# A change to a kernel

A Trainium2 kernel in raw Bass. Each change is traced through the code before it is run; then its result is given, and at the end why.

## The inputs

From the reference program:

~~~python
D_MODEL = 1024
BATCH = 1
SEQ = 256
DEPTH = 1
GLA_HEADS = 4
GLA_DK = D_MODEL // 2
GLA_DV = D_MODEL
GLA_GATE_RANK = 16
GLA_TAU = 16.0
GLA_CHUNK = 64
DSA_HEADS = 8
DSA_HEAD_DIM = 128
DSA_LATENT = 256
IDX_HEADS = 8
IDX_DIM = 64
DSA_TOPK = 256
Q_BLOCK = 128
PEER_HEADS = 8
PEER_NKEYS = 128
PEER_NEXPERTS = PEER_NKEYS * PEER_NKEYS
PEER_DKEY = 256
PEER_TOPK = 16
PEER_TOKEN_BLOCK = 128
NORM_EPS = 1e-6
IN_SIZES = (GLA_DK, GLA_DK, GLA_DV, GLA_DV, GLA_GATE_RANK,
            DSA_HEADS * DSA_HEAD_DIM, DSA_LATENT, IDX_HEADS * IDX_DIM, IDX_DIM, IDX_HEADS,
            D_MODEL, D_MODEL)
IN_TOTAL = sum(IN_SIZES)
PLE_DIM = 256
D_CONF = D_MODEL // 2
D_SC = D_MODEL // 2
N_GROUPS_CONF = 8
N_GROUPS_SC = 8
CONF_KERNEL = 31
SC_KERNEL = 3
FFN_KERNEL = 3
D_FF = 2816
EPS = 1e-6
W_IN_COLS = 2 * D_CONF + 3 * D_SC + 2 * D_MODEL
_drawn_inputs = setup_inputs
def setup_inputs(seed=0):
    out = dict(first_inputs(seed))
    for name, value in second_inputs(seed + 1).items():
        if name != "x":
            out[name + "_2"] = value
    return out
def setup_inputs(seed=0):
    import zlib
    import numpy as np
    out = dict(_drawn_inputs(seed))
    spreads = {}
    factors = {'gla_b_gate': 7.207,
     'gla_norm_g': 3.852,
     'dsa_kv_norm_g': 3.141,
     'b_gate_2': 8.0,
     'conv_a_b_2': 4.56,
     'ln_a_g_2': 3.478,
     'ln_a_b_2': 8.0,
     'conv_f_b_2': 6.11,
     'g_ple_2': 24.142}
    for name, (base, spread) in spreads.items():
        noise = np.random.default_rng([zlib.crc32(name.encode()), seed]).standard_normal(out[name].shape)
        drawn = base * np.exp(spread * noise) if base else spread * noise
        out[name] = __import__('jax').numpy.asarray(drawn.astype(out[name].dtype))
    for name, factor in factors.items():
        out[name] = (out[name] * factor).astype(out[name].dtype)
    return out
~~~

## The kernel

This version passes the check below. Parts that the changes do not touch are left out, as marked.

~~~python
from contextlib import ExitStack
import concourse.bass as bass
from concourse import mybir
F32 = mybir.dt.float32
U32 = mybir.dt.uint32
F32R = mybir.dt.float32r
ALU = mybir.AluOpType
ACT = mybir.ActivationFunctionType
X = mybir.AxisListType.X
P = 128
T = 256
NT = T // P
D = 1024
KD = D // P
# ... lines 15 to 21 left out
AH, LAT, IH, TOPK = 8, 256, 8, 64
# ... lines 23 to 47 left out
def work_table():
    chunks, blocks, at = [], [], {}
    def chunk(key, name, kt, col, n, k0=0):
        at[key] = len(chunks)
        chunks.append((key, name, kt, k0, col, n))
    def block(key, engine, c=None):
# ... lines 54 to 101 left out
CHUNKS, BLOCKS = work_table()
# ... lines 103 to 113 left out
    at, last, before = [], {}, []
    for n, (key, _, _) in enumerate(BLOCKS):
        if key[0] == "pq":
            b = key[1] % 3
        elif n < FIRST_B:
            b = n % BANKS
        elif key[0] == "pg":
            b = 4 + key[1] % 4
        else:
            b = (4, 5, 6, 7, 0, 1)[(n - FIRST_B) % 6]
        at.append(b)
        before.append(last.get(b))
        last[b] = n
    return at, before
BANK_OF, BANK_BEFORE = banks()
HALVES = [("n1", KD), ("ba", 1), ("bb", 1), ("wo", KD), ("n2", KD), ("z", KD), ("o", KD), ("up", KD), ("pg", KD)]
NORMS = ["kv", "n2", "nff", "np", "nl"]
def halves(stage, k=0):
    names = [name for name, _ in HALVES]
    return sum(n for _, n in HALVES[:names.index(stage)]) + k + 1
def norm_count(tag):
    return NORMS.index(tag) + 1
def chunk_of(n):
    return BLOCKS[n][2]
def split_count(c, k=KD - 1):
    n = PARTED.index(c)
# ... lines 140 to 146 stand in the diff
        def S(name):
            if name not in made:
                made[name] = ctx.enter_context(nc.semaphore(name))
            return made[name]
        def sb(name, shape, dt=F32):
            return ctx.enter_context(nc.sbuf_tensor(name, shape, dt))
        ps = ctx.enter_context(nc.psum_tensor("ps", [P, 8, 512], F32))
        BK = [ps[:, b, :] for b in range(8)]
        epsc, csil, mod, iota16 = sb("epsc", [P, 2]), sb("csil", [P, KD]), sb("mod", [P, KD]), sb("iota16", [P, EK])
        topu = sb("topu", [P, 2, EK], U32)
        ciu = sb("ciu", [P, 3, EK], U32)
        rowid = sb("rowid", [P, 2, EK], U32)
        adaT = sb("adaT", [P, 48])
        sb("to_line", [P, 8])
        ident, ones = sb("ident", [P, P]), sb("ones", [P, P])
        negdist = sb("negdist", [P, NT, T])
        vec = sb("vec", [P, 4, P])
        keyT = sb("keyT", [P, 2, P])
        xT = sb("xT", [P, KD, T])
        with ExitStack() as over:
            x2_lo = over.enter_context(nc.sbuf_tensor("x2_lo", [P, KD, T + 2], F32R))
        sq = sb("sq", [P, KD, T])
        stat = sb("stat", [P, 2, T])
        SIZE = 28352
        LINE, ASIDE = 64, 16
# ... lines 172 to 189 left out
        def view(*dims):
            n = 1
            for d in dims:
                n *= d
            a = flat_at(at[0], n)
            at[0] += n
            if len(dims) == 2:
                a = a.rearrange("p (a b) -> p a b", b=dims[1])
            if len(dims) == 3:
                a = a.rearrange("p (a b c) -> p a b c", b=dims[1], c=dims[2])
            if len(dims) == 4:
                a = a.rearrange("p (a b c d) -> p a b c d", b=dims[1], c=dims[2], d=dims[3])
            return a
# ... lines 203 to 213 left out
        x2_hi = alias("x2_hi", a_hT - KD * (T + 2) - 48, KD, T + 2)
        e_raw, e_hi = again(a_ring, RAW, HALF), alias("e_hi", a_ring + RAW * HALF, 3, HALF)
        e_lo = alias("e_lo", a_ring, RAW, HALF)
        at[0] = 0
        a_qk = at[0]
        gq, gk = view(GH, T), view(GH, T)
        a_gv = at[0]
        gv = view(NT, D)
        dqT, kvT = view(AH, T), view(2, T)
        a_o = at[0]
        iqT, ikT, low, _ = view(4, T), view(2, T), view(T), view(T)
        a_gr = at[0]
        gr = view(KD, T)
        a_r1 = at[0]
        la, cum, ediff, ework = (view(GH * T) for _ in range(4))
        a_kend = at[0]
        kendT = view(2 * GH, P)
        attn = view(2 * GH, P)
        a_gT = at[0]
        gT = view(KD, T)
        wgate = again(a_gT, 512)
        at[0] = a_gT + KD * T
        wuv = view(AH, 2, P)
        ada_slot = view(2, D)
# ... lines 238 to 250 stand in the diff
        ada_slots = [again(0, 2, D), again(a_gv, 2, D), again(a_gr, 2, D), ada_slot]
        oT = again(a_o, KD, T)
        dsaT = again(a_qk, AH, T)
        comb = again(a_gv, KD, T)
        state = again(a_r1, 3, GH, DV)
        za = again(a_r1, KD, T)
# ... lines 257 to 262 stand in the diff
        at[0] = 0
        h2tok = view(NT, D)
        cur = view(2 * NKEY)
        cur2 = view(2 * NKEY)
        cand = view(EK, EK)
        cand2 = view(EK, EK)
        oneh = cand2
        top = view(2, EK)
        topi = view(2, EK)
        best = view(EK)
        ci = view(2, EK)
        pick = view(2, EK)
        expb = view(EK)
        gst = view(4)
        dots = view(2, EK)
        soft = view(2, EK)
        gel = view(2, EK)
        amul = view(2, EK)
        assert at[0] <= 2 * D + 1536
        qs = again(2 * D + 1536, 4, T + 2)
        at[0] += LINE - 8 + ASIDE
        s_all = view(NT * EH + 2, 2 * NKEY)
        a_raw = at[0]
        a_diag = a_raw + 8 * 2 * D
# ... lines 287 to 355 left out
        def _(sp):
            def load_ada(i):
                slot = i % 4 if i < ADA_FIRST else 3
                before = i - 4 if i < ADA_FIRST else i - 1
                if before >= 0:
                    sp.wait_ge(S("ada_dot"), 2 * before + 2)
                sp.dma_start(ada_slots[slot].rearrange("p a b -> p (a b)"), w["ada_w"][ADA_ORDER[i]]
                             ).then_inc(S(f"ada_in{slot}"), 16)
            def load_early(n):
                _, name, kt, _, at_w, nn = CHUNKS[n]
                if n >= RAW:
                    sp.wait_ge(S("product"), last_product(n - RAW) + 1)
                sp.dma_start(e_raw[:, n % RAW, 0:kt * nn], w[name][at_w // HALF, :, 0:kt * nn]).then_inc(arrival(n)[0], 16)
            def load(n):
                key, name, kt, k0, c0, nn = CHUNKS[n]
                r = n - FIRST_C
                if r < SLOTS:
                    sp.wait_ge(S("v_used"), (N_HEAD - 1) * EK + 2 * r + 2)
                    if r == 0:
                        sp.wait_ge(S(f"rows_in{PAIRS - 1}"), 32 * (N_HEAD - 1) + 16)
                        for q in range(4):
                            sp.dma_start(quarter(raw[:, 0, :], q), quarter(w[name][c0], q)).then_inc(arrival_first(q)[0], 16)
                        return
                    if r:
                        sp.wait_ge(S("last_row"), LAST_ROW)
                elif CHUNKS[n - SLOTS][0][0] == "down" and CHUNKS[n - SLOTS][0][2] == 0:
                    sp.wait_ge(S("down_half"), CHUNKS[n - SLOTS][0][1] + 1)
                else:
                    sp.wait_ge(S("product"), last_product(n - SLOTS) + 1)
                sp.dma_start(raw[:, r % SLOTS, 0:kt * nn], w[name][c0]).then_inc(arrival(n)[0], 16)
            load_ada(0)
            load_ada(1)
            sp.dma_start(xT[:, :, :], w["x_t"]).then_inc(S("x_in"), 16)
            sp.dma_start(vec[:, 0, :], w["vectors"][:, 0, :]).then_inc(S("vec_in"), 16)
            load_ada(2)
            load_ada(3)
            load_early(0)
            for i in range(4, ADA_START):
                load_ada(i)
            for n in range(1, FIRST_C):
                load_early(n)
                key = CHUNKS[n][0]
                for i in ADA_AFTER.get(n, ()):
# ... lines 399 to 406 stand in the diff
                load(n)
                if n == CHUNK_AT[("z", 5)]:
                    sp.wait_ge(S("nm_added"), 1)
                    sp.dma_start(pleT, w["ple_t"].rearrange("(k p) t -> p k t", p=P)).then_inc(S("p_in"), 16)
            for i in range(2):
                sp.wait_ge(S("out_cp"), i + 1)
                sp.dma_start(out[0, 0:P, i * 512:(i + 1) * 512], otok[:, 0, i * 512:(i + 1) * 512]
                             ).then_inc(S("stored"), 16)
            for i in range(2):
                sp.wait_ge(S("out_cp_v"), i + 1)
                sp.dma_start(out[0, P:T, i * 512:(i + 1) * 512], otok[:, 1, i * 512:(i + 1) * 512]
                             ).then_inc(S("stored"), 16)
            sp.wait_ge(S("stored"), 16 * 4)
        @block.gpsimd
        def _(pool):
            n_chain = [0]
            def link(ins, name=None):
                if name is None:
                    n_chain[0] += 1
                    ins.then_inc(S("pool_step"), 1)
                    pool.wait_ge(S("pool_step"), n_chain[0])
                else:
                    ins.then_inc(S(name), 1)
            link(pool.memset(ident[:, :], 0.0))
            link(pool.affine_select(out=ident[:, :], in_=ident[:, :], compare_op=ALU.not_equal, fill=1.0, base=0,
                                    pattern=[[-1, P]], channel_multiplier=1), "ident")
# ... lines 433 to 482 left out
        def _(pe):
            done = [0]
            def begin(key):
# ... lines 486 to 500 left out
                _, _, kt, _, _, nn = CHUNKS[c]
                whole = raw[:, (c - FIRST_C) % SLOTS, 0:kt * nn]
                return BK[BANK_OF[n]], whole.rearrange("p (k n) -> p k n", n=nn)
            def product(key, rhs, c0, m=P, kt=KD, ready=None):
                bank, wt = begin(key)
                for k in range(kt):
                    if ready:
                        pe.wait_ge(S(ready), k + 1)
                    mm = pe.matmul(bank[0:m, 0:T], wt[:, k, c0:c0 + m], rhs[:, k, :], start=k == 0, stop=k == kt - 1)
# ... lines 510 to 548 left out
            def products(name, rhs, c0, kt=KD, ready=None):
                for b in range(8):
                    product((name, b), rhs, c0(b), kt=kt, ready=ready if b == 0 else None)
# ... lines 552 to 596 left out
            def plain(name, b):
                product_parted((name, b), n_hi, n_lo)
            for b in range(2):
                index(2 * b)
                index(2 * b + 1)
                plain("kv", b)
                if b == 0:
                    pe.wait_ge(S("taken_A"), taken_by("A", BLOCK_AT[("low", 0)]))
                    for t in range(NT):
                        mm = pe.transpose(BK[7][:, t * IH:(t + 1) * IH], low[32:32 + IH, t * P:(t + 1) * P],
                                          ident[32:32 + IH, 32:32 + IH])
                    mm.then_inc(S("iw_mm"), 1)
            for b in range(6):
                index(4 + 2 * b)
                index(5 + 2 * b)
                plain("dq", b)
                if b == 3:
                    sum_all("kv_sq", "norm_ss", 2, pr, 6)
            for b in range(6, 8):
                plain("dq", b)
            pe.wait_ge(S("rel"), NT * IH)
            pe.wait_ge(S("small_in"), 48)
            for h in range(GH):
                mm = pe.matmul(BK[4 + h // 2][:, (h % 2) * T:(h % 2 + 1) * T], wgate[0:16, h * P:(h + 1) * P],
                               low[0:16, :], start=True, stop=True)
# ... lines 622 to 641 stand in the diff
                mm.then_inc(S("kend_mm"), 1)
                plain("gr", i)
            for i in range(2):
                pe.wait_ge(S("kendT"), i + 1)
                for j in range(4 * i, 4 * i + 4):
                    h, t = j // 2, j % 2
                    mm = pe.matmul(BK[6 + i][:, (j % 4) * P:(j % 4 + 1) * P], gk[:, h, t * P:(t + 1) * P],
                                   gq[:, h, t * P:(t + 1) * P], start=True, stop=True)
                mm.then_inc(S("attn_mm"), 1)
                plain("gr", 2 + i)
            pe.wait_ge(S("attn_cp"), 1)
            for n in range(3):
                t, half = n // 2, slice((n % 2) * CH, (n % 2 + 1) * CH)
                if n:
                    pe.wait_ge(S("state"), n)
                for h in range(GH):
                    mm = pe.matmul(BK[6 + h // 2][:, (h % 2) * DV:(h % 2 + 1) * DV], kendT[half, 2 * h + t, :],
                                   gv[half, t, h * DV:(h + 1) * DV], start=True, stop=True)
                mm.then_inc(S("update_mm"), 1)
                plain("gr", 4 + n)
            pe.wait_ge(S("state"), 3)
            pe.wait_ge(S("attn_ready"), 1)
            for h in range(GH):
                if h == 2:
                    plain("gr", 7)
                if h >= 2:
                    pe.wait_ge(S("o_cp"), h - 1)
                for b in range(2):
                    for t in range(NT):
                        o = BK[6 + h % 2][:, b * T + t * P:b * T + (t + 1) * P]
                        mm = pe.matmul(o, gv[:, t, h * DV + b * P:h * DV + (b + 1) * P], attn[:, 2 * h + t, :],
                                       start=True, stop=False, skip_group_check=True)
                        for n in (2 * t, 2 * t + 1):
                            if n:
                                c = (n % 2) * CH
                                mm = pe.matmul(o[:, c:c + CH], state[:, n - 1, h, b * P:(b + 1) * P],
# ... lines 678 to 719 stand in the diff
                if h:
                    head_mix(h - 1)
                plain(name, 2 * h % 8)
                if h == 0:
                    pe.wait_ge(S("o_sq"), GH)
                    for i in range(GH):
                        for b in range(2):
# ... lines 727 to 736 stand in the diff
                head_turn(h)
            pe.wait_ge(S("x_lo"), halves("ba"))
            for b in range(8):
# ... lines 740 to 747 stand in the diff
            abreast("wo", 2, m_hi, m_lo, "wo")
            for b in range(2, 8):
                product_parted(("wo", b), m_hi, m_lo)
            def head_scores(h):
                if h == 0:
                    pe.wait_ge(S("norm_std"), norm_count("n2"))
                if h >= 2:
                    pe.wait_ge(S("scores"), NT * (h - 1))
                pe.wait_ge(S("taken_A"), taken_by("A", BLOCK_AT[("pq", 2 * h + 1)]))
                q = [qs[:, (2 * h + half) % 4, :] for half in range(2)]
                for half in range(2):
                    mm = pe.matmul(BK[3][:, (2 * (h % 2) + half) * P:(2 * (h % 2) + half + 1) * P],
                                   q[half][:, T:T + 1].broadcast_to([P, P]), keyT[:, half, :], start=True, stop=True)
                mm.then_inc(S("score_mm"), 1)
                for t in range(NT):
                    for half in range(2):
                        mm = pe.matmul(BK[4 + h % 2][:, (2 * t + half) * P:(2 * t + half + 1) * P],
                                       q[half][:, t * P:(t + 1) * P], keyT[:, half, :], start=True, stop=True)
                mm.then_inc(S("score_mm"), 1)
            def turn_h2(i):
                pe.wait_ge(S("h2"), 4 * (i % 2) + 4)
                for k in range(4 * (i % 2), 4 * (i % 2) + 4):
                    mm = pe.transpose(BK[6 + i % 2][:, (k % 4) * P:(k % 4 + 1) * P],
                                      hT[:, k, (i // 2) * P:(i // 2 + 1) * P], ident[:, :])
                mm.then_inc(S("h2_mm"), 1)
# ... lines 773 to 786 left out
            def turn_experts(t):
                for b in range(2):
                    pe.wait_ge(S("experts"), 2 * t + b + 1)
                    for k in range(4 * b, 4 * b + 4):
                        mm = pe.transpose(BK[2 * t + b][:, (k % 4) * P:(k % 4 + 1) * P],
                                          pacc[:, t, k * P:(k + 1) * P], ident[:, :])
# ... lines 793 to 843 left out
            products("yb", sT, lambda b: b * P, kt=CC)
# ... lines 845 to 851 left out
            for b in range(8):
                product(("pl", b), pleT, b * P, kt=2)
            products("ya", acc, lambda b: b * P, kt=CC, ready="branch_a")
# ... lines 855 to 885 left out
            def turn_out(k):
                pe.wait_ge(S("x5g"), k + 1)
                for t in range(NT):
                    mm = pe.transpose(BK[2 * t + k // 4][:, (k % 4) * P:(k % 4 + 1) * P],
                                      x5g[:, k, t * P:(t + 1) * P], ident[:, :])
                mm.then_inc(S("out_mm"), 1)
            abreast("pg", 4, h_hi, h_lo, "pg", between=lambda: sum_two("np"), after=4)
# ... lines 893 to 912 left out
        def _(act):
            n_of = {}
            def link(ins, name="act_step"):
                n_of[name] = n_of.get(name, 0) + 1
                ins.then_inc(S(name), 1)
                act.wait_ge(S(name), n_of[name])
            taken = [0]
            def take(key, out, func=ACT.Copy, m=slice(0, P), n=T, **kw):
# ... lines 921 to 926 left out
            def part():
# ... lines 928 to 936 left out
                act.activation(hi, whole, ACT.Copy).then_inc(S("w_hi"), 1)
            def part_first():
# ... lines 939 to 942 left out
                for q in range(4):
                    act.wait_ge(*arrival_first(q))
                    act.activation(quarter(hi, q), quarter(whole, q), ACT.Copy).then_inc(S("w_hi"), 1)
            def hi_of_x(k, gain):
                act.activation(h_hi[:, k, :], xT[:, k, :], ACT.Copy, scale=gain).then_inc(S("x_hi"), 1)
# ... lines 948 to 967 left out
            for k in range(KD):
                ins = act.activation(hT[:, k, :], hT[:, k, :], ACT.Copy, scale=mod[:, k:k + 1])
# ... lines 970 to 978 left out
            act.dma_start(keyT[:, :, :], w["keys"]).then_inc(S("small_in"), 16)
            act.dma_start(wgate[0:16, :], w["gla_w_gate_up"][0]).then_inc(S("small_in"), 16)
# ... lines 981 to 994 left out
            act.activation(ikT[0:64, 0, :], BK[BANK_OF[BLOCK_AT[("ik", 0)]]][0:64, 0:T], ACT.Copy)
# ... lines 996 to 998 left out
            for b in range(2):
                relu(2 * b)
                relu(2 * b + 1)
                take(("kv", b), kvT[:, b, :])
                if b == 0:
                    act.wait_ge(S("iw_mm"), 1)
                    act.activation(iw.rearrange("p a b -> p (a b)"), BK[7][:, 0:NT * IH], ACT.Copy, scale=IH ** -0.5
                                   ).then_inc(S("iw_cp"), 1)
            act.wait_ge(S("taken_A"), taken[0])
            act.activation(pr[:, :, :], kvT[:, :, :], ACT.Square).then_inc(S("kv_sq"), 1)
            for b in range(6):
# ... lines 1010 to 1013 left out
                take(("dq", b), dqT[:, b, :])
            act.wait_ge(S("norm_ss"), norm_count("kv"))
            inverse_root(stat[:, 1, :], BK[6][:, 0:T], LAT, "norm_std")
            part()
            for b in range(6, 8):
                take(("dq", b), dqT[:, b, :])
# ... lines 1020 to 1054 left out
            for i in range(2):
                act.wait_ge(S("kend_mm"), i + 1)
                act.activation(kendT[:, 4 * i:4 * i + 4, :].rearrange("p a b -> p (a b)"), BK[6 + i],
                               ACT.Copy).then_inc(S("kendT"), 1)
                gate_r(i)
            part()
            for i in range(2):
                act.wait_ge(S("attn_mm"), i + 1)
                if i == 0:
                    act.wait_ge(S("pool_consts"), 1)
                src = BK[6 + i].rearrange("p (a b) -> p a b", b=P)
                for c in range(2):
                    half = slice(c * CH, (c + 1) * CH)
                    ins = act.activation(attn[half, 4 * i:4 * i + 4, half], src[half, :, half], ACT.Copy)
                if i == 0:
                    gate_r(2)
            ins.then_inc(S("attn_cp"), 1)
            gate_r(3)
            part()
            gate_r(4)
            gate_r(5)
            part()
            gate_r(6)
            for h in range(GH):
                if h == 2:
                    gate_r(7)
                act.wait_ge(S("o_mm"), h + 1)
                act.activation(oT[:, 2 * h:2 * h + 2, :].rearrange("p a b -> p (a b)"), BK[6 + h % 2],
# ... lines 1083 to 1101 stand in the diff
                                         bias=sm[:, 2 + t:3 + t], accum_out=sm[:, 4 + t:5 + t])
                ins.then_inc(S("p_exp"), 1)
                take((name, b0), gate[:, b0, :])
                if h == 0:
                    act.wait_ge(S("o_ss"), 1)
                    for i in range(2):
                        ins = act.activation(ostd[:, i * 512:(i + 1) * 512], BK[6 + i], ACT.Ln, scale=1.0 / DV,
                                             bias=epsc[:, 0:1])
# ... lines 1110 to 1123 stand in the diff
            act.activation(zb[:, :, :], zb[:, :, :], ACT.Sigmoid).then_inc(S("gates"), 1)
            act.wait_ge(S("dsa_cp"), AH)
            act.activation(d_hi[:, :, :], dsaT[:, :, :], ACT.Copy).then_inc(S("x_hi"), 1)
            part()
            part()
            part()
            for b in range(8):
                if b in (0, 1, 3, 5):
                    part()
                act.wait_ge(S("comb"), b + 1)
                act.activation(m_hi[:, b, :], comb[:, b, :], ACT.Copy).then_inc(S("x_hi"), 1)
            def soften(g):
                act.wait_ge(S("best"), g + 1)
                act.sem_inc(S("tick"), 1)
                act.activation(expb, best, ACT.Exp, bias=gst[:, 0:1], accum_out=gst[:, 1:2]).then_inc(S("best_exp"), 1)
            part()
            act.wait_ge(S("ada_sum"), 4)
            act.activation(x2_hi[:, :, T:T + 2], adaT[:, 24:32].rearrange("p (a b) -> p a b", b=1).broadcast_to([P, KD, 2]),
                           ACT.Copy)
            for k in range(KD):
                if k in (0, 4, 6):
                    part()
                act.wait_ge(S("taken_V"), taken_by("V", BLOCK_AT[("wo", k)]))
                act.activation(x2_hi[:, k, 0:T], xT[:, k, :], ACT.Copy, scale=mod[:, k:k + 1]).then_inc(S("x_hi"), 1)
                act.activation(hT[:, k, :], xT[:, k, :], ACT.Square).then_inc(S("n2_sq"), 1)
# ... lines 1149 to 1157 left out
            def copy_shifted(h):
# ... lines 1159 to 1162 left out
                act.activation(shifted[:, at:at + 2 * NKEY], BK[3][:, at:at + 2 * NKEY], ACT.Copy).then_inc(S("shifted"), 1)
# ... lines 1164 to 1167 left out
            def copy_h2(i):
                act.wait_ge(S("h2_mm"), i + 1)
                act.activation(h2tok[:, i // 2, (i % 2) * 512:(i % 2 + 1) * 512], BK[6 + i % 2],
                               ACT.Copy).then_inc(S("h2tok"), 1)
# ... lines 1172 to 1187 left out
            def weigh(g, p, even):
# ... lines 1189 to 1193 left out
                for j in (2 * p, 2 * p + 1):
                    act.activation(amul[:, even, j:j + 1], gel[:, even, j:j + 1], ACT.Copy, scale=soft[:, even, j:j + 1]
                                   ).then_inc(S("act_head"), 1)
                for j in (2 * p, 2 * p + 1):
                    act.wait_ge(S("act_head"), 2 + j % 2)
                    act.activation(diag[:, j, :], ident[:, :], ACT.Copy,
                                   scale=amul[:, even, j:j + 1]).then_inc(S("diag"), 1)
                act.sem_inc(S("act_head"), -3)
            def weigh_one(g, j, even):
# ... lines 1203 to 1205 left out
                act.activation(amul[:, even, j:j + 1], gel[:, even, j:j + 1], ACT.Copy, scale=soft[:, even, j:j + 1]
                               ).then_inc(S("act_head"), 1)
                act.wait_ge(S("act_head"), 2)
                act.activation(diag[:, j, :], ident[:, :], ACT.Copy, scale=amul[:, even, j:j + 1]).then_inc(S("diag"), 1)
                act.sem_inc(S("act_head"), -2)
            def weigh_last(g, j, even):
# ... lines 1212 to 1214 left out
                act.activation(amul[:, even, j:j + 1], gel[:, even, j:j + 1], ACT.Copy, scale=soft[:, even, j:j + 1]
# ... lines 1216 to 1221 left out
            def copy_experts(t, b):
                act.wait_ge(S("v_used"), EK * EH)
                act.activation(pacc[:, t, b * 512:(b + 1) * 512], BK[4 + 2 * t + b], ACT.Copy).then_inc(S("experts"), 1)
# ... lines 1225 to 1274 left out
            for i in range(2):
                for n in range(PE_TAPS):
                    tap = CK - PE_TAPS + n
                    act.activation(tap_diag[:, i * PE_TAPS + n, :], ident[:, :], ACT.Copy,
# ... lines 1279 to 1284 left out
            for b in range(CC):
                act.activation(sT[:, b, :], cpad[:, b, 0:T], ACT.Copy, scale=col("conv_b_w_2", b)).then_inc(S("act_conv"), 1)
# ... lines 1287 to 1317 left out
            for k in range(KD):
                act.wait_ge(S("comb2"), k + 1)
                act.activation(c_hi[:, k, :], comb2[:, k, :], ACT.Copy).then_inc(S("x_hi"), 1)
# ... lines 1321 to 1335 left out
            def part_f(b):
                act.wait_ge(S("taken_V"), taken_by("V", BLOCK_AT[("up", 4 * (b // 2) + 2 + b % 2)]))
                act.activation(f_hi[:, b, :], fT(b), ACT.Copy).then_inc(S("f_hi"), 1)
# ... lines 1339 to 1351 left out
            for d in range(8):
                if d >= 2 and d % 2 == 0:
                    for k in (d - 2, d - 1):
                        after_residual("down", "np", col("g_ple_2", k), k)
                if parted[0] < len(PARTED) - 1:
                    part()
            for k in (6, 7):
                after_residual("down", "np", col("g_ple_2", k), k)
# ... lines 1360 to 1362 left out
            late_root("np")
# ... lines 1364 to 1367 left out
            def ready_out(k):
                act.wait_ge(S("x5"), k + 1)
                act.activation(sq[:, k, :], xT[:, k, :], ACT.Square).then_inc(S("nl_sq"), 1)
                if k < KD - 1:
                    act.activation(x5g[:, k, :], xT[:, k, :], ACT.Copy, scale=col("g_final_2", k)).then_inc(S("x5g"), 1)
# ... lines 1373 to 1383 left out
            for i in range(2):
                act.activation(otok[:, 0, i * 512:(i + 1) * 512], BK[i], ACT.Copy, scale=csil[:, 0:1]
                               ).then_inc(S("out_cp"), 1)
        @block.vector
        def _(v):
            n_of = {}
            def link(ins, name="vec_step"):
                n_of[name] = n_of.get(name, 0) + 1
                ins.then_inc(S(name), 1)
                v.wait_ge(S(name), n_of[name])
# ... lines 1394 to 1477 left out
            index_pair(0)
            rest()
            index_pair(1)
            ada(11)
            index_pair(2)
            rest()
            index_pair(3)
            ada(12)
            index_pair(4)
            rest()
            index_pair(5)
            ada(13)
            index_pair(6)
            rest()
            top_rounds(0, 3)
            index_pair(7)
            rest()
            top_rounds(0, 3)
            v.wait_ge(S("norm_std"), norm_count("kv"))
            for k in range(2):
                ins = stt(kvT[:, k, :], kvT[:, k, :], col("dsa_kv_norm_g", k), stat[:, 1, :])
            link(ins, "kv_h")
            top_rounds(0, 2)
            picked(0)
# ... lines 1502 to 1509 stand in the diff
            picked(1)
            rest()
            v.wait_ge(S("gate_ln"), 1)
            v.wait_ge(S("pool_consts"), 1)
            link(v.tensor_scalar(la, la, 0.0, None, ALU.min))
            link(v.tensor_tensor(la, la, cum, ALU.subtract))
            for h in range(GH):
                ins = v.tensor_tensor_scan(cum[:, h * T:(h + 1) * T], scanmask, la[:, h * T:(h + 1) * T], 0.0,
                                           ALU.mult, ALU.add)
            link(ins)
            by_chunk = [a.rearrange("p (n c) -> p n c", c=CH) for a in (cum, ediff, ework)]
            link(v.tensor_tensor(by_chunk[1], by_chunk[0][:, :, CH - 1:CH].broadcast_to([P, 4 * GH, CH]), by_chunk[0],
                                 ALU.subtract), "gate_sum")
            rest()
            rest()
            v.wait_ge(S("gate_exp"), 1)
            v.wait_ge(S("taken_A"), taken_by("A", BLOCK_AT[("gk", 3)]))
            flat = lambda a: a.rearrange("p a b -> p (a b)")
            v.tensor_copy(decay.rearrange("p (n c) -> p n c", c=1), by_chunk[2][:, :, CH - 1:CH])
            stt(flat(gq), flat(gq), DK ** -0.5, ework)
            v.tensor_tensor(ediff, flat(gk), ediff, ALU.mult)
            link(v.tensor_tensor(flat(gk), flat(gk), la, ALU.mult), "gla_in")
            rest()
            ada(14)
            rest()
            rest()
            ada(15)
            rest()
            rest()
            for n in range(3):
                v.wait_ge(S("update_mm"), n + 1)
                for h in range(GH):
                    u = BK[6 + h // 2][:, (h % 2) * DV:(h % 2 + 1) * DV]
                    if n == 0:
                        ins = v.tensor_copy(state[:, 0, h, :], u)
                    else:
                        ins = stt(state[:, n, h, :], state[:, n - 1, h, :], decay[:, 4 * h + n:4 * h + n + 1], u,
                                  ALU.mult, ALU.add)
                link(ins, "state")
                if n == 0:
                    rest()
                    ada(16)
            rest()
            ada(17)
            ada(18)
            v.wait_ge(S("madd_ready"), NT)
            def masked(h):
                for t in range(NT):
                    nk = P * (t + 1)
                    ins = stt(rel[:, t, 0:nk], negdist[:, t, 0:nk], 2.0 ** -(h + 1), madd[:, t, 0:nk], ALU.mult, ALU.add)
# ... lines 1560 to 1566 stand in the diff
                for t in range(NT):
                    nk = P * (t + 1)
                    ins = stt(pr[:, t, 0:nk], BK[5][:, t * P:t * P + nk], P ** -0.5, rel[:, t, 0:nk], ALU.mult, ALU.add)
                link(ins)
                for t in range(NT):
                    ins = v.tensor_reduce(sm[:, t:t + 1], pr[:, t, 0:P * (t + 1)], X, ALU.max)
                link(ins)
                link(v.tensor_scalar(sm[:, 2:4], sm[:, 0:2], -1.0, None, ALU.mult), "logits")
                rest()
                v.wait_ge(S("p_exp"), h + 1)
                link(v.reciprocal(sm[:, 6:8], sm[:, 4:6]))
                for t in range(NT):
                    nk = P * (t + 1)
                    ins = v.tensor_scalar(pr[:, t, 0:nk], pr[:, t, 0:nk], sm[:, 6 + t:7 + t], None, ALU.mult)
                link(ins, "p_ready")
                if h + 1 < AH:
                    masked(h + 1)
                if h:
                    head_copy(h - 1)
                if h >= 3:
                    ada(16 + h)
                if h == 1:
                    v.wait_ge(S("o_std"), 1)
                    for b in range(8):
                        ins = stt(oT[:, b, :], oT[:, b, :], col("gla_norm_g", b), ostd[:, (b // 2) * T:(b // 2 + 1) * T])
# ... lines 1592 to 1600 left out
            head_copy(AH - 1)
            ada_done(16, 48, ADA_HALVES)
            v.wait_ge(S("gates"), 1)
            for b in range(8):
                if b in (2, 4, 6):
                    rest()
                if b == 5:
                    v.wait_ge(S("x_hi"), halves("bb"))
                    v.tensor_tensor(d_lo[:, :, :], dsaT[:, :, :], d_hi[:, :, :].bitcast(F32), ALU.subtract
# ... lines 1610 to 2010 left out
            for d in range(8):
# ... lines 2012 to 2014 left out
                if d == 6:
                    for k in (4, 5):
                        lo_of_x("pg", k, col("g_ple_2", k))
                    gather_squares("np", "np_sq", 1)
                    gather_squares("np", "np_sq", 2)
# ... lines 2020 to 2028 left out
            gather_squares("np", "np_sq", 3)
# ... lines 2030 to 2051 left out
def layouts(inputs, np):
    def tiled(t):
        return np.transpose(t.reshape(-1, P, t.shape[1]), (1, 0, 2)).reshape(P, -1)
    def chunks(a, *pieces):
        out = []
        for piece in pieces:
            out.append(tiled(np.concatenate([a[:, c0:c1] for c0, c1 in piece], axis=1)))
        return np.ascontiguousarray(np.stack(out))
    def even(a, n):
        return chunks(a, *[[(c, c + n)] for c in range(0, a.shape[1], n)])
    def row(name):
        return np.asarray(inputs[name])[0]
    w_in, ada = row("w_in"), row("w_ada")
    at = {"iq": O_IQ, "kv": O_KV, "dq": O_DQ, "gq": O_GQ, "gk": O_GK, "gv": O_GV, "gr": O_GR, "za": O_ZA, "zb": O_ZB}
    more = {"ba": row("w_branch_a"), "bb": row("w_branch_b"), "wo": row("w_out"), "pq": row("peer_w_q")}
    early = np.zeros((len(EARLY), P, HALF), np.float32)
    for n, (name, j) in enumerate(EARLY):
        if name == "ik":
            t = np.zeros((D, N_IK), np.float32)
            for c0, at_c, n_c in ((O_IK, 0, 64), (O_IK, 64, 64), (O_LOW, 128, 16), (O_IW, IW_COL, IH)):
                t[:, at_c:at_c + n_c] = w_in[:, c0:c0 + n_c]
        elif name in at:
            t = w_in[:, at[name] + 256 * j:at[name] + 256 * (j + 1)]
        else:
            t = more[name][:, 256 * j:256 * (j + 1)]
        early[n, :, 0:KD * t.shape[1]] = tiled(t)
    ada_w = np.transpose(np.transpose(ada).reshape(ADA_HALVES, 2, P, D), (0, 2, 1, 3)).reshape(ADA_HALVES, P, 2 * D)
    vectors = np.zeros((P, 4, P), np.float32)
    for name, t, r, n in ROWS:
# ... lines 2081 to 2086 stand in the diff
    order += [[(c, c + 512)] for c in (1536, 2048, 1024, 3584, 4096, 2560, 3072)]
# ... lines 2088 to 2094 stand in the diff
            "down_w": np.ascontiguousarray(np.concatenate(lower)), "pg_w": even(row("w_ple_gate_2"), 512),
            "pl_w": even(row("w_ple_2"), D),
            "ple_t": np.ascontiguousarray(np.transpose(np.asarray(inputs["p_2"])[0, 0])),
            "experts": np.concatenate([row("peer_u"), row("peer_v")], axis=1)}
def kernel(**inputs):
    import numpy as np
    import concourse.bacc as bacc
    from concourse.bass_utils import run_bass_kernel_spmd
    nc = bacc.Bacc("TRN2", target_bir_lowering=False, num_devices=1)
    arrays, w = {}, {}
    given = {name: np.ascontiguousarray(inputs[name]) for name in INPUTS}
    given.update(layouts(inputs, np))
    for name, a in given.items():
        arrays["in_" + name] = a
        w[name] = nc.dram_tensor("in_" + name, a.shape, mybir.dt.from_np(a.dtype), kind="ExternalInput").ap()
    out = nc.dram_tensor("out_0", (1, T, D), F32, kind="ExternalOutput").ap()
    two_blocks(nc, w, out)
    r = run_bass_kernel_spmd(nc, [arrays], core_ids=[0])
    return r.results[0]["out_0"]
~~~

## The check

Each version is built for the chip and then run in the instruction-level simulator with its race detector on. The run must end, and the outputs must be finite and agree with the reference within bounds. A version can fail by a data race, a semaphore race, a deadlock, NaN or inf, wrong values, a read of memory that it has not written, or a refusal by the build. The simulator fills memory that was never written with NaN and refuses most reads of bytes that still belong to an earlier tile.

## Change 1, to the kernel above

~~~diff
--- before.py
+++ after.py
@@ -140,7 +140,7 @@
     if n < PARTED_EARLY:
         return n + 1
     return n + 1 + (k // 2 if n == PARTED_EARLY else KD // 2 - 1)
-INPUTS = ["dsa_w_uk", "dsa_w_uv", "gla_w_gate_up"]
+INPUTS = ["dsa_w_uv", "gla_w_gate_up"]
 def two_blocks(nc, w, out):
     with ExitStack() as ctx:
         made = {}
@@ -238,13 +238,12 @@
         c_all = view(D)
         scanmask = view(T)
         decay = view(GH * 4)
-        ckv_tok = view(NT, LAT)
         madd = view(NT, T)
         score, work = view(T), view(T)
         m8 = view(8)
         rel, pr = view(2, T), view(2, T)
         pT = view(3, P)
-        qlat, olat = view(2, T), view(2, T)
+        headkv = view(2, 2 * T)
         sm = view(8)
         iw = view(NT, IH)
         assert at[0] <= SIZE, at[0]
@@ -257,6 +256,7 @@
         zb = again(a_kend, KD, T)
         ostd = again(a_r1 + KD * T, GH * T)
         wuk = sq[:, :, :]
+        wuk_h = wuk.rearrange("p a b -> p (a b)").rearrange("p (h b d) -> p h b d", b=2, d=P)
         g_hi, g_lo = alias("g_hi", a_gr, KD, T), alias("g_lo", a_gT, KD, T)
         d_hi, d_lo = alias("d_hi", a_o, KD, T), alias("d_lo", a_qk, KD, T)
         m_hi, m_lo = alias("m_hi", a_gr, KD, T), alias("m_lo", a_gv, KD, T)
@@ -399,8 +399,7 @@
                     load_ada(i)
                 if key == ("dq", 1):
                     sp.wait_ge(S("n1_ss"), KD)
-                    sp.dma_start(wuk.rearrange("p a b -> p (a b)").rearrange("p (h c) -> p h c", c=LAT),
-                                 w["dsa_w_uk"][0].rearrange("h d c -> d h c")).then_inc(S("dsa_in"), 16)
+                    sp.dma_start(wuk, w["wuk_t"]).then_inc(S("dsa_in"), 16)
                 if key == ("dq", 3):
                     sp.dma_start(wuv, w["dsa_w_uv"][0].rearrange("h (b c) d -> c h b d", c=P)).then_inc(S("dsa_in"), 16)
             for n in range(FIRST_C, len(CHUNKS)):
@@ -622,20 +621,12 @@
             mm.then_inc(S("gate_mm"), 1)
             for b in range(4):
                 plain("gq", b)
-                if b == 0:
-                    pe.wait_ge(S("kv_h"), 1)
-                    for t in range(NT):
-                        for i in range(2):
-                            mm = pe.transpose(BK[7][:, t * LAT + i * P:t * LAT + (i + 1) * P],
-                                              kvT[:, i, t * P:(t + 1) * P], ident[:, :])
-                    mm.then_inc(S("ckv_mm"), 1)
             for b in range(4):
                 plain("gk", b)
             for j in range(4):
                 for t in range(NT):
                     product_tok(("gv", j, t), t, 0, 256)
             pe.wait_ge(S("gla_in"), 1)
-            pe.wait_ge(S("ckv_tok"), 1)
             for i in range(2):
                 for j in range(4 * i, 4 * i + 4):
                     mm = pe.transpose(BK[6 + i][:, (j % 4) * P:(j % 4 + 1) * P], ediff[:, j * P:(j + 1) * P], ident[:, :])
@@ -678,42 +669,38 @@
                                                gq[:, h, t * P + c:t * P + c + CH], start=False, stop=n % 2 == 1,
                                                skip_group_check=True)
                 mm.then_inc(S("o_mm"), 1)
-            wuk_h = wuk.rearrange("p a b -> p (a b)").rearrange("p (h c) -> p h c", c=LAT)
-            def head_query(h):
+            def head_kv(h):
                 for b in range(2):
-                    mm = pe.matmul(BK[4][:, b * T:(b + 1) * T], wuk_h[:, h, b * P:(b + 1) * P], dqT[:, h, :],
-                                   start=True, stop=True)
-                mm.then_inc(S("qlat_mm"), 1)
-            def head_logits(h):
-                pe.wait_ge(S("qlat"), h + 1)
+                    pe.matmul(BK[4][:, 0:T], wuk_h[:, h, b, :], kvT[:, b, :], start=b == 0, stop=b == 1)
                 for t in range(NT):
                     for b in range(2):
-                        mm = pe.matmul(BK[5][:, t * P:t * P + P * (t + 1)], qlat[:, b, t * P:(t + 1) * P],
-                                       kvT[:, b, 0:P * (t + 1)], start=b == 0, stop=b == 1)
+                        mm = pe.matmul(BK[4][:, T + t * P:T + (t + 1) * P], kvT[:, b, t * P:(t + 1) * P],
+                                       wuv[:, h, b, :], start=b == 0, stop=b == 1)
+                mm.then_inc(S("headkv_mm"), 1)
+            def head_logits(h):
+                pe.wait_ge(S("headkv"), h + 1)
+                for t in range(NT):
+                    mm = pe.matmul(BK[5][:, t * P:t * P + P * (t + 1)], dqT[:, h, t * P:(t + 1) * P],
+                                   headkv[:, h % 2, 0:P * (t + 1)], start=True, stop=True)
                 mm.then_inc(S("logit_mm"), 1)
             def head_turn(h):
                 pe.wait_ge(S("p_ready"), h + 1)
-                if h:
-                    pe.wait_ge(S("dsa_cp"), h)
                 for i, (t, kt) in enumerate(((0, 0), (1, 0), (1, 1))):
                     mm = pe.transpose(BK[6][:, i * P:(i + 1) * P], pr[:, t, kt * P:(kt + 1) * P], ident[:, :])
                 mm.then_inc(S("pT_mm"), 1)
             def head_mix(h):
                 pe.wait_ge(S("pT"), h + 1)
-                for b in range(2):
-                    for t in range(NT):
-                        for kt in range(t + 1):
-                            mm = pe.matmul(BK[7][:, b * T + t * P:b * T + (t + 1) * P],
-                                           ckv_tok[:, kt, b * P:(b + 1) * P], pT[:, t + kt, :],
-                                           start=kt == 0, stop=kt == t)
-                mm.then_inc(S("olat_mm"), 1)
-            def head_out(h):
-                pe.wait_ge(S("olat"), h + 1)
-                for b in range(2):
-                    mm = pe.matmul(BK[6][:, 0:T], wuv[:, h, b, :], olat[:, b, :], start=b == 0, stop=b == 1)
+                if h:
+                    pe.wait_ge(S("dsa_cp"), h)
+                for t in range(NT):
+                    for kt in range(t + 1):
+                        mm = pe.matmul(BK[7][:, t * P:(t + 1) * P],
+                                       headkv[:, h % 2, T + kt * P:T + (kt + 1) * P], pT[:, t + kt, :],
+                                       start=kt == 0, stop=kt == t)
                 mm.then_inc(S("dsa_mm"), 1)
             pe.wait_ge(S("dsa_in"), 32)
-            head_query(0)
+            pe.wait_ge(S("kv_h"), 1)
+            head_kv(0)
             for h in range(AH):
                 name = "za" if h < 4 else "zb"
                 head_logits(h)
@@ -727,10 +714,8 @@
                             mm = pe.matmul(BK[6 + i // 2][:, (i % 2) * T:(i % 2 + 1) * T], ones[:, :], gT[:, 2 * i + b, :],
                                            start=b == 0, stop=b == 1)
                     mm.then_inc(S("o_ss"), 1)
-                if h:
-                    head_out(h - 1)
                 if h + 1 < AH:
-                    head_query(h + 1)
+                    head_kv(h + 1)
                 plain(name, 2 * h % 8 + 1)
                 if h == 0:
                     pe.wait_ge(S("o_log"), 1)
@@ -740,8 +725,6 @@
                 product_parted(("ba", b), g_hi, g_lo)
                 if b == 0:
                     head_mix(AH - 1)
-                if b == 1:
-                    head_out(AH - 1)
             pe.wait_ge(S("x_lo"), halves("bb"))
             for b in range(8):
                 product_parted(("bb", b), d_hi, d_lo)
@@ -1083,19 +1066,14 @@
                                ACT.Copy).then_inc(S("o_cp"), 1)
                 act.wait_ge(S("o_cp"), h + 1)
                 act.activation(gT[:, 2 * h:2 * h + 2, :], oT[:, 2 * h:2 * h + 2, :], ACT.Square).then_inc(S("o_sq"), 1)
-            def query(h):
-                act.wait_ge(S("qlat_mm"), h + 1)
-                act.activation(qlat.rearrange("p a b -> p (a b)"), BK[4], ACT.Copy).then_inc(S("qlat"), 1)
-            def mixed(h):
-                act.wait_ge(S("olat_mm"), h + 1)
-                act.activation(olat.rearrange("p a b -> p (a b)"), BK[7], ACT.Copy).then_inc(S("olat"), 1)
-            query(0)
+            def copy_kv(h):
+                act.wait_ge(S("headkv_mm"), h + 1)
+                act.activation(headkv[:, h % 2, :], BK[4], ACT.Copy).then_inc(S("headkv"), 1)
+            copy_kv(0)
             for h in range(AH):
                 name, gate = (("za", za), ("zb", zb))[h // 4]
                 b0 = 2 * h % 8
                 part()
-                if h:
-                    mixed(h - 1)
                 act.wait_ge(S("logits"), h + 1)
                 for t in range(NT):
                     ins = act.activation(pr[:, t, 0:P * (t + 1)], pr[:, t, 0:P * (t + 1)], ACT.Exp,
@@ -1110,14 +1088,13 @@
                     link(ins, "o_log")
                     act.activation(ostd, ostd, ACT.Exp, scale=-0.5).then_inc(S("o_std"), 1)
                 if h + 1 < AH:
-                    query(h + 1)
+                    copy_kv(h + 1)
                 take((name, b0 + 1), gate[:, b0 + 1, :])
                 act.wait_ge(S("pT_mm"), h + 1)
                 act.activation(pT.rearrange("p a b -> p (a b)"), BK[6][:, 0:3 * P], ACT.Copy).then_inc(S("pT"), 1)
                 if h == 3:
                     act.wait_ge(S("gla_out"), 1)
                     act.activation(g_hi[:, :, :], gT[:, :, :], ACT.Copy).then_inc(S("x_hi"), 1)
-            mixed(AH - 1)
             act.wait_ge(S("taken_A"), taken[0])
             act.activation(za[:, :, :], za[:, :, :], ACT.Sigmoid).then_inc(S("gates"), 1)
             part()
@@ -1502,8 +1479,6 @@
             rest()
             top_rounds(1, 3)
             rest()
-            v.wait_ge(S("ckv_mm"), 1)
-            link(v.tensor_copy(ckv_tok[:, :, :], BK[7].rearrange("p (a b) -> p a b", b=LAT)), "ckv_tok")
             top_rounds(1, 3)
             rest()
             top_rounds(1, 2)
@@ -1560,7 +1535,7 @@
                 link(ins)
             def head_copy(h):
                 v.wait_ge(S("dsa_mm"), h + 1)
-                link(v.tensor_copy(dsaT[:, h, :], BK[6][:, 0:T]), "dsa_cp")
+                link(v.tensor_copy(dsaT[:, h, :], BK[7][:, 0:T]), "dsa_cp")
             masked(0)
             for h in range(AH):
                 v.wait_ge(S("logit_mm"), h + 1)
@@ -2081,6 +2056,7 @@
         vectors[:, t, r:r + n] = np.asarray(inputs[name]).reshape(n, P).T
     keys = np.stack([np.transpose(row("peer_sub_keys_1")), np.transpose(row("peer_sub_keys_2"))], axis=1)
     x_t = np.transpose(np.transpose(row("x")).reshape(KD, P, T), (1, 0, 2))
+    wuk_t = np.transpose(row("dsa_w_uk").reshape(AH, P, 2, P), (3, 0, 2, 1)).reshape(P, KD, T)
     z, up, down = row("w_in_2"), row("w_up_2"), row("w_down_2")
     d_ff, half = FB * P, FB // 2 * P
     order = [[(512, 768), (0, 256)], [(768, 1024), (256, 512)]]
@@ -2088,7 +2064,7 @@
     pairs = [[(c, c + 256), (d_ff + c, d_ff + c + 256)] for c in range(0, d_ff, 256)]
     lower = [chunks(a, [(c, c + 256)]) for c in range(0, D, 256) for a in (down[:half], down[half:])]
     return {"early_w": early, "ada_w": np.ascontiguousarray(ada_w), "vectors": vectors,
-            "keys": np.ascontiguousarray(keys),
+            "keys": np.ascontiguousarray(keys), "wuk_t": np.ascontiguousarray(wuk_t),
             "c_row": np.ascontiguousarray(np.asarray(inputs["c"]).reshape(1, D)), "x_t": np.ascontiguousarray(x_t),
             "z_w": chunks(z, *order), "yb_w": even(row("w_b_out_2"), D), "ya_w": even(row("w_a_out_2"), D),
             "o_w": even(row("w_o_2"), 512), "up_w": chunks(up, *pairs),
~~~

### Trace

1. Hunks in order.
- INPUTS drops `dsa_w_uk`.
- The views `ckv_tok` (512 words), `qlat` and `olat` (512 each) go; `headkv = view(2, 2 * T)` (1024) comes.
- `wuk_h` is now viewed [P, h, b, d].
- The sync DMA loads `wuk` from `w["wuk_t"]` and still raises `dsa_in` by 16.
- PE loses the `ckv_mm` transposes on BK[7] and the waits on `kv_h` (early) and `ckv_tok`.
- `head_query` becomes `head_kv` on BK[4]. `head_logits` reads `dqT` and `headkv`. `head_turn` loses its `dsa_cp` wait. `head_mix` writes BK[7][:, 0:T] and gains that wait. `head_out` goes.
- ACT: `query`/`mixed` become `copy_kv`.
- Vector: the `ckv_tok` copy goes, and `head_copy` reads BK[7].
- `layouts` adds `wuk_t`.

2. Is `wuk_t` laid out correctly? The old load `h d c -> d h c` shows w_uk[h, d, c] with sizes 8, 128, 256. `reshape(AH, P, 2, P)` gives [h, d, b, c']. `transpose (3, 0, 2, 1)` gives [c', h, b, d], 128 by 8·2·128 = 2048, which reshapes to (P, 8, 256), the shape of `wuk`. `wuk_h` splits 2048 as (h b d) with b=2, d=128. So `wuk_h[c', h, b, d] = w_uk[h, d, 128b+c']`. `given.update(layouts(...))` runs before the DRAM tensors are made, so `w["wuk_t"]` exists.

3. Is the mathematics the same?
- K part: `matmul(BK[4][:, 0:T], wuk_h[:, h, b, :], kvT[:, b, :])` contracts over c' and sums over b, giving K[d, token]: 128 by 256.
- V part: for token tile t, lhsT `kvT[:, b, t*P:(t+1)*P]` and rhs `wuv[:, h, b, :]` give V[token, d] at columns 256+128t. Both halves make 512 fp32, one bank.
- Logits: lhsT `dqT[:, h, tile t]` [d, q], rhs K[d, 0:128(t+1)]. Output is columns 0:128 for t=0 and 128:384 for t=1, exactly where Vector reads `BK[5][:, t * P:t * P + nk]`.
- Mix: lhsT V tile kt [key, d], rhs `pT[:, t + kt, :]`. `head_turn` stored (0,0), (1,0), (1,1) at 0, 1, 2, which equals t+kt. The output is [d, q], as `dsaT[:, h, :]` needs. Only the order of multiplication changes.

4. Do the accumulation flags hurt each other? In BK[4] three groups run one after another: K (b=0 start, b=1 stop), V tile 0, V tile 1. The Trainium skill's PSUM page says a first matmul clears bits over the bank but not data, and every earlier group has already stopped. BK[7] has tile 0 (one matmul) and then tile 1 (start, stop), also sequential. No group is open across a start.

5. Are `head_kv(0)`'s operands ready? `kvT` is finished by the `stt` pair whose last has `link(ins, "kv_h")`, and `pe.wait_ge(S("kv_h"), 1)` now stands directly before `head_kv(0)`. `pe.wait_ge(S("dsa_in"), 32)` covers both weights, since two DMAs of 16 are the only printed increments. `dqT` is first read in `head_logits(0)` after `headkv` >= 1; that is an ACT increment made after all ACT's `take(("dq", b), ...)`, on a strict-FIFO engine. The bytes of gq/gk, which `dsaT` covers, are last read by `attn_mm` and `o_mm` matmuls earlier on PE.

6. BK[4] reuse. Iteration h of PE runs logits(h), mix(h-1), plain, kv(h+1), plain, turn(h). `head_kv(h+1)` overwrites the bank that `copy_kv(h)` reads. At h=0, `head_logits(0)` waited `headkv` >= 1; at h=3, >= 4; at h=6, before kv(7), >= 7. Each is the copy just before. The gate matmuls' use of BK[4] and BK[5] is over, because `gla_in` follows `gate_ln` and `gate_exp` on Vector.

7. Can `headkv` slot h%2 be overwritten too soon? `copy_kv(h+1)` fills the slot of head h-1. Its last reader is `head_mix(h-1)`, which PE issues before `head_kv(h+1)`; `act.wait_ge(S("headkv_mm"), h + 2)` is met by the last matmul of the latter. The Trainium skill's TensorE page says matmuls start and end in program order, so mix(h-1) has read its slot. For h=1: mix(0) reads slot 0, then kv(2), then the copy into slot 0. For h=6: mix(5) reads slot 1, and kv(7) fills slot 1 afterwards. `head_mix(7)` reads slot 1, with no copy after.

8. BK[7] between Vector and PE. `head_mix(h)` overwrites what `head_copy(h-1)` reads, and waits `dsa_cp` >= h when h>0. For h=1: `dsa_cp` >= 1 comes from `head_copy(0)`, in Vector's iteration 1. For h=7 it wants 7, from `head_copy(6)` in iteration 7. At h=0, BK[7] last held the `o_ss` sums; ACT's Ln of them is linked as `o_log`, and PE waited `o_log` before turn(0), ahead of mix(0). The bank is later used by `turn_h2(1)`, behind "h2", far past the `dsa_cp` AH wait that gates `d_hi`.

9. BK[6] with the `dsa_cp` wait removed from `head_turn`. Vector no longer reads BK[6] for heads. The remaining reader is ACT's copy into `pT`; before turn(h), `head_mix(h-1)` has waited `pT` >= h. For h=0, `o_log` covers it. `pT` itself is rewritten after `pT_mm` >= h+1, which follows mix(h-1) on PE. BK[5] is rewritten by logits(h) only after turn(h-1) waited `p_ready` >= h, past the read of the logits.

10. Could the new wait deadlock? PE iteration h needs `pT` h (ACT, end of iteration h-1) and `dsa_cp` h-1 (Vector, iteration h-1). Vector iteration h needs `logit_mm` h+1, then `p_exp` h+1, then `dsa_mm` h for `head_copy(h-1)`; PE issues mix(h-1) right after logits(h), with no need of Vector's iteration h. ACT's `copy_kv(h+1)` waits for kv(h+1), which PE reaches after the plain block whose result ACT takes earlier. At the end, mix(7) wants `dsa_cp` >= 7, done inside Vector's loop, and `head_copy(7)` follows the loop. No cycle closes.

11. Removed blocks. With the `ckv` transposes gone, kend's transposes into BK[6] and BK[7] still follow `gla_in`. PE's `rel` wait comes after Vector has used `iw`, whose ACT copy was the earlier read of BK[7]; the lines inside `rest` and `index_pair` are left out. On Vector, `rest()` now meets `top_rounds(1, 3)` directly, as it does at the next printed `rest()`/`top_rounds(1, 2)` pair. The body is left out, but its safety likely does not hang on the removed copy, since another call has the same neighbour; that is an analogy and no proof.

12. ACT lost `mixed(AH - 1)`. What follows: the `za` sigmoid waits `taken_A`; `d_hi` waits `dsa_cp` AH, hence past mix(7). `m_hi` shares a_gr with `g_hi`, but needs `comb`, which needs "bb" products that PE issues after all "ba". `wuk`, `wuv` and `kvT` are last read by kv(7), no later than before.

13. Space falls: -512-1024+1024 = -512 words. `madd` to `iw` move down by up to 512; `c_all`, `scanmask` and `decay` stay put. The printed overlays za, zb, ostd, state and comb, on fixed addresses, lie below the moved views. Aliases in omitted lines cannot be checked.

14. Weighing: operands are fp32 SBUF into PSUM at partition 0, each output within a bank. The riskiest new access is ACT's write of `headkv` slot (h+1)%2 over head h-1's values; `headkv_mm` h+2, issued after `head_mix(h-1)`, closes it. The next riskiest, BK[7], is closed by the moved `dsa_cp` wait. The forecast is a pass, the remaining risk lying in omitted aliases.

Verdict before the run: it passes the check (chance of passing: 91 in 100).

### Result

The version passed the check. It also gave the right result on a Trainium2 chip.

## Why change 1 passed

A near version failed with a data race:

~~~text
PsumBankConflict: PSUM bank conflict (core 0): PE WRITE(ps) and the earlier DVE READ(ps) both use PSUM bank 7, partitions 0-31, and nothing orders them: the earlier instruction is DVE instruction #211 and engine PE is only synchronized with DVE instructions through #208.
Prior Instruction I-9389 : DVE TensorCopy wait:S[dsa_mm]>=1 out=[dt.float32@arena_set:[[30400, 128], [1, 256]]] in=[dt.float32@ps_set+3584:[[4096, 128], [1, 256]]]  update:S[dsa_cp]++1
[cut]
~~~

From that version to this one:

~~~diff
--- before.py
+++ after.py
@@ -691,9 +691,9 @@
             def head_mix(h):
                 pe.wait_ge(S("pT"), h + 1)
-                if h >= 2:
-                    pe.wait_ge(S("dsa_cp"), h - 1)
+                if h:
+                    pe.wait_ge(S("dsa_cp"), h)
                 for t in range(NT):
                     for kt in range(t + 1):
-                        mm = pe.matmul(BK[7][:, h % 2 * T + t * P:h % 2 * T + (t + 1) * P],
+                        mm = pe.matmul(BK[7][:, t * P:(t + 1) * P],
                                        headkv[:, h % 2, T + kt * P:T + (kt + 1) * P], pT[:, t + kt, :],
                                        start=kt == 0, stop=kt == t)
@@ -1536,5 +1536,5 @@
             def head_copy(h):
                 v.wait_ge(S("dsa_mm"), h + 1)
-                link(v.tensor_copy(dsaT[:, h, :], BK[7][:, h % 2 * T:(h % 2 + 1) * T]), "dsa_cp")
+                link(v.tensor_copy(dsaT[:, h, :], BK[7][:, 0:T]), "dsa_cp")
             masked(0)
             for h in range(AH):
~~~

The place most likely to break is BK[7]. PE's `head_mix(h)` writes it while Vector's `head_copy(h-1)` may still be reading it.

In Vector's iteration h, `link(ins, "p_ready")` comes before `head_copy(h - 1)`. The chain `p_ready`, `pT_mm`, `pT` therefore lets PE reach `head_mix(h)` without the copy having run. Only `if h: pe.wait_ge(S("dsa_cp"), h)` orders the two. `head_mix(1)` waits for 1 from `head_copy(0)`, and `head_mix(7)` waits for 7 from `head_copy(6)`.

The near version alternated column halves of the one bank and waited `dsa_cp` >= h - 1, only from h = 2, so `head_mix(1)` had no such wait. Its message names a Vector copy with `wait:S[dsa_mm]>=1` reading `ps_set+3584`, which is 7 · 512, for 256 columns. That is `head_copy(0)` in bank 7. The PE writer is not printed; likely it is `head_mix(1)`, at columns 256 to 511, with PE synchronized only through DVE #208 while the copy is #211.

The deciding rule is in the message and in the Trainium skill's PSUM page: two engines conflict by bank and 32-partition quadrant, even at disjoint columns. Splitting a bank is not double-buffering. This version uses one half and the full wait.

`headkv` may alternate slots because it is in SBUF, and PE issues `head_mix(h-1)` before `head_kv(h+1)`, whose completion ACT awaits.

The trace in hindsight. The forecast was right. Step 8 decided it: it names the BK[7] pair and counts the `dsa_cp` wait at h = 1 and h = 7, and step 10 shows that the stricter wait closes no cycle. Step 11 rests partly on analogy, since the bodies of `rest`, `index_pair` and `top_rounds` are left out, and step 13 leaves aliases in omitted lines open. The pass settles both doubts for this version's simulator run. The separate chip run gave the right result.

To carry over. When a change moves a result that PE writes and another engine reads into a reused PSUM bank, check that each write waits for the previous copy out of that bank, even if the columns differ. A wait one iteration looser suits only PSUM buffers that share no bank and 32-partition quadrant; for buffers over all 128 partitions, as here, that means separate banks.
